# A change to a kernel

A Trainium2 kernel in raw Bass. Each change is traced through the code before it is run; then its result is given, and at the end why.

## The inputs

From the reference program:

~~~python
D_MODEL = 1024
BATCH = 1
SEQ = 512
DEPTH = 2
GRID_W = 64
CTX_LEN = 256
EPS = 1e-6
ATTN_Q_BLOCK = 128
NA_HEADS = 4
NA_HEAD_DIM = 64
NA_WIN_H = 8
NA_WIN_W = 16
NA_WIDTH = NA_HEADS * NA_HEAD_DIM
MLA_HEADS = 4
MLA_Q_RANK = 256
MLA_KV_RANK = 128
MLA_NOPE_DIM = 64
MLA_ROPE_DIM = 32
MLA_V_DIM = 64
MLA_WIDTH = MLA_HEADS * MLA_V_DIM
ROPE_THETA = 10000.0
GLA_HEADS = 4
GLA_DK = 64
GLA_DV = 128
GLA_KW = GLA_HEADS * GLA_DK
GLA_VW = GLA_HEADS * GLA_DV
GLA_GATE_RANK = 16
GLA_TAU = 16.0
GLA_CHUNK = 64
N_BRANCH = 3
N_EXPERTS = 16
EXPERT_FF = 1024
EC_CAPACITY = 2
IN_SIZES = (NA_WIDTH, NA_WIDTH, NA_WIDTH,
            MLA_Q_RANK, MLA_KV_RANK, MLA_ROPE_DIM,
            GLA_KW, GLA_KW, GLA_VW, GLA_GATE_RANK, GLA_GATE_RANK, GLA_VW,
            D_MODEL, D_MODEL, D_MODEL)
D_IN = sum(IN_SIZES)
kernel_name = 'hybrid_na_mla_gla_ec_diffusion_block'
_drawn_inputs = setup_inputs
def setup_inputs(seed: int = 0) -> dict:
    key = jax.random.key(seed)
    ks = iter(jax.random.split(key, 32))
    def nrm(shape, std):
        return jax.random.normal(next(ks), shape, jnp.float32) * std
    def gain(shape):
        return 1.0 + nrm(shape, 0.02)
    D = D_MODEL
    return {
        'x': nrm((BATCH, SEQ, D), 1.0),
        'c': nrm((BATCH, D), 1.0),
        'ctx': nrm((BATCH, CTX_LEN, D), 1.0),
        'c_ctx': nrm((D,), 1.0),
        'ada_w': nrm((DEPTH, D, 6 * D), 0.5 * D ** -0.5),
        'ada_b': nrm((DEPTH, 6 * D), 0.01),
        'norm1': gain((DEPTH, D)),
        'norm2': gain((DEPTH, D)),
        'w_in': nrm((DEPTH, D, D_IN), D ** -0.5),
        'na_rpb': nrm((DEPTH, NA_HEADS, 2 * NA_WIN_H - 1, 2 * NA_WIN_W - 1), 0.1),
        'mla_q_norm': gain((DEPTH, MLA_Q_RANK)),
        'mla_w_uq': nrm((DEPTH, MLA_Q_RANK, MLA_HEADS * (MLA_NOPE_DIM + MLA_ROPE_DIM)), MLA_Q_RANK ** -0.5),
        'mla_kv_norm': gain((DEPTH, MLA_KV_RANK)),
        'mla_w_ukv': nrm((DEPTH, MLA_KV_RANK, MLA_HEADS * (MLA_NOPE_DIM + MLA_V_DIM)), MLA_KV_RANK ** -0.5),
        'gla_w_af': nrm((DEPTH, GLA_GATE_RANK, GLA_KW), GLA_GATE_RANK ** -0.5),
        'gla_b_af': 1.0 + nrm((DEPTH, GLA_KW), 0.5),
        'gla_w_ab': nrm((DEPTH, GLA_GATE_RANK, GLA_KW), GLA_GATE_RANK ** -0.5),
        'gla_b_ab': 1.0 + nrm((DEPTH, GLA_KW), 0.5),
        'gla_o_norm': gain((DEPTH, GLA_DV)),
        'w_br_a': nrm((DEPTH, NA_WIDTH, D), NA_WIDTH ** -0.5),
        'w_br_b': nrm((DEPTH, MLA_WIDTH, D), MLA_WIDTH ** -0.5),
        'w_br_c': nrm((DEPTH, GLA_VW, D), GLA_VW ** -0.5),
        'w_out': nrm((DEPTH, D, D), D ** -0.5),
        'moe_router': nrm((DEPTH, D, N_EXPERTS), D ** -0.5),
        'moe_w_gate': nrm((DEPTH, N_EXPERTS, D, EXPERT_FF), D ** -0.5),
        'moe_w_up': nrm((DEPTH, N_EXPERTS, D, EXPERT_FF), D ** -0.5),
        'moe_w_down': nrm((DEPTH, N_EXPERTS, EXPERT_FF, D), EXPERT_FF ** -0.5),
        'final_norm': gain((D,)),
    }
def setup_inputs(seed=0):
    import zlib
    import numpy as np
    out = dict(_drawn_inputs(seed))
    spreads = {}
    factors = {'ada_b': 4.844,
     'norm1': 7.158,
     'norm2': 6.112,
     'na_rpb': 8.0,
     'mla_q_norm': 8.0,
     'mla_kv_norm': 8.0,
     'gla_o_norm': 8.0,
     'final_norm': 3.116}
    for name, (base, spread) in spreads.items():
        noise = np.random.default_rng([zlib.crc32(name.encode()), seed]).standard_normal(out[name].shape)
        drawn = base * np.exp(spread * noise) if base else spread * noise
        out[name] = __import__('jax').numpy.asarray(drawn.astype(out[name].dtype))
    for name, factor in factors.items():
        out[name] = (out[name] * factor).astype(out[name].dtype)
    return out
~~~

## The kernel

This version passes the check below. Parts that the changes do not touch are left out, as marked.

~~~python
from contextlib import ExitStack
import numpy as np
import concourse.bass as bass
from concourse import mybir
F32 = mybir.dt.float32
F32R = mybir.dt.float32r
ALU = mybir.AluOpType
ACT = mybir.ActivationFunctionType
AX_X = mybir.AxisListType.X
P = 128
D = 1024
KD = D // P
SEQ, CTX = 512, 256
TOK = SEQ + CTX
NT = TOK // P
CT = CTX // P
DEPTH = 2
# ... lines 18 to 28 left out
E = 16
CAPL, CAPC = 2 * SEQ // E, 2 * CTX // E
GE = 4
# ... lines 32 to 36 left out
PAIR_SLOTS = 8
SLOTS_OF = (PAIR_SLOTS + 3, PAIR_SLOTS + 4)
# ... lines 39 to 45 left out
PAIR_LOADS = [(j, matrix, kp) for what, j, kp in PAIR_STEPS for matrix in (("gate", "up") if what == "gu" else ("down",))]
PER_TURN = len(PAIR_LOADS)
# ... lines 48 to 70 left out
K_ID, K_TRI, K_IOTA, K_WIN, K_COS, K_SIN, K_ONE, K_ROW = 0, 128, 384, 448, 512, 640, 768, 896
# ... lines 72 to 101 left out
def hybrid_kernel(nc, a, out):
    ctx = ExitStack()
    with ctx:
# ... lines 105 to 108 left out
        def sems(name):
            return [sem(f"{name}{l}") for l in range(DEPTH)]
# ... lines 111 to 114 left out
        with (nc.sbuf_tensor("oT", [P, KD, TOK], F32) as oT, nc.sbuf_tensor("ring", [P, 2, 16 * KB], F32) as ring,
# ... lines 116 to 135 left out
        st = sb("st", [P, 64])
# ... lines 137 to 146 left out
        oTf = oT[:, :, :].rearrange("p a b -> p (a b)")
# ... lines 148 to 150 left out
        def carve(flat, kb, *dims):
            n = int(np.prod(dims))
            v = flat[:, int(kb * KB):int(kb * KB) + n]
            if len(dims) == 1:
                return v
            names = "abcd"[:len(dims)]
            return v.rearrange(f"p ({' '.join(names)}) -> p {' '.join(names)}",
                               **{c: d for c, d in zip(names, dims)})
        ar = arena[:, :]
# ... lines 160 to 163 left out
        ones = cst[:, K_ONE:K_ONE + P]
        xn1 = carve(ar, 0, NT, D)
        xn2 = carve(oTf, 0, NT, D)
# ... lines 167 to 170 left out
        ada_w = {"na": [carve(ar, 32, KD, 256), carve(ar, 40, KD, 256)], "mla": [carve(ar, 44, KD, 256), carve(ar, 57, KD, 256)]}
        first_w = [carve(oTf, 0, KD, 512)] + [carve(ar, 24 + 16 * i, KD, 512) for i in range(3)]
# ... lines 173 to 184 left out
        softp = [carve(oTf, 0, TOK), carve(ar, 60, TOK)]
        g_log = [carve(oTf, 3, TOK), carve(ar, 63, TOK)]
        b_cum = [carve(oTf, 6, TOK), carve(ar, 66, TOK)]
        e_pos = [carve(oTf, 9, TOK), carve(ar, 69, TOK)]
        e_neg = [carve(oTf, 12, TOK), carve(ar, 72, TOK)]
        k_end = [carve(oTf, 15, TOK), carve(ar, 75, TOK)]
        aT = carve(oTf, 18, TOK)
        scan_keep = carve(ar, 89, TOK)
        decay = sb("decay", [P, 2, 2, NCH])
        naqT, nakT = carve(oTf, 0, 2, TOK), carve(oTf, 6, 2, TOK)
# ... lines 195 to 229 left out
        aff, slot = carve(hTf, 21, NT, E), carve(hTf, 21.5, NT, E)
        p_raw = [carve(ar, 8 * i, 2, D) for i in range(PAIR_SLOTS)]
        p_raw = [p_raw + [carve(oTf, 8 * i, 2, D) for i in range(3)],
                 p_raw + [carve(x_flat, 0, 2, D), carve(oTf, 0, 2, D), carve(ar, 74, 2, D), carve(ar, 82, 2, D)]]
        def raw_pair(l, g, i):
            return p_raw[l][(g * PER_TURN + i) % SLOTS_OF[l]]
        p_hidT, p_xg = carve(ar, 64, KD, CAPL), carve(ar, 66, KD, GE, CAPL)
        c_hidT, c_xg, c_act = carve(ar, 64, KD, ROWS), carve(ar, 67, KD, GE, ROWS), carve(ar, 79, 3, 512)
        fin_row = carve(ar, 90, D)
        fin = carve(ar, 4, SEQ // P, D)
        ps = [ctx.enter_context(nc.psum_tensor(f"ps{i}", [P, 512], F32)) for i in range(8)]
        rpb_scratch = [nc.dram_tensor(f"rpb_scratch{l}", [H * 15, PADW], F32, kind="Internal").ap()
                       for l in range(DEPTH)]
# ... lines 243 to 249 stand in the diff
            return sum(ADA[n] for n in names[:names.index(stage)])
        def ada_late(stage):
            return range(ada_first(stage), ada_first(stage) + ADA[stage])
        def ada_events(stage, point, points):
            h0, n, events = ada_first(stage), ADA[stage] * KD, []
# ... lines 255 to 258 left out
            if point == points - 1:
                events.append((h0 + ADA[stage] - 1, None))
            return events
        def unit_events(stage, u, place):
            u -= UNITS_AHEAD
            h = ada_first(stage) + u
            if not 0 <= u < ADA[stage]:
                return []
            return {"early": [(h, k) for k in range(KD)], "last": [(h, None)]}.get(place, [])
# ... lines 268 to 281 stand in the diff
            return pair_in[LATE_SLOTS[i - 3]], 16 * (1 + LATE_SLOTS[:i - 3].count(LATE_SLOTS[i - 3]))
        def ada_home(h):
            if h < ada_first("na"):
                return first_w[h // 2][:, :, 256 * (h % 2):256 * (h % 2) + 256]
            return ada_w["na" if h < ada_first("mla") else "mla"][h % 2]
        def chunk_parts(m):
            w = sum(width for _, width in CHUNKS[m])
            return [carve(flat, at + 8 * (m % 2), KD, w) for flat, at in ((ringf, 0), (ring_r, 16), (ring_r, 0))]
        def chunk_count(l, m):
            return 16 * (l * sum(len(c) for c in CHUNKS[m % 2::2]) + sum(len(c) for c in CHUNKS[m % 2:m + 1:2]))
        def segments(l):
            return (LAT, CX) if l < DEPTH - 1 else (LAT,)
        def q_tiles(l):
            return list(range(NT)) if l < DEPTH - 1 else list(range(CT, NT))
# ... lines 296 to 321 left out
        MIX_AT = ([("na", u, place) for u in range(24) for place in (0, 1)] + [("lat", t, place) for t in range(NT) for place in (0, 1)]
                  + [("mla", u, place) for u in range(18) for place in (0, 1)],
                  [("na", u, place) for u in range(16) for place in ((0, 1) if u % 3 == 0 else (0,))]
                  + [("lat", t, place) for t in range(1, NT - 1) for place in (0, 1)]
                  + [("mla", u, place) for u in range(14) for place in ((0, 1) if u % 3 == 0 and u < 12 else (0,))])
        def mix_half(l, stage, u, place):
            return divmod(MIX_AT[l].index((stage, u, place)), 2) if (stage, u, place) in MIX_AT[l] else None
        def mix_ended(l, stage, u):
            for place in (0, 1):
                at = mix_half(l, stage, u, place)
# ... lines 332 to 334 left out
        def mix_bank(l, stage, i):
            if stage == "lat":
# ... lines 337 to 343 left out
        def chunk_end(l, m):
            return sum(job[0] <= m for job in all_jobs(l))
# ... lines 346 to 348 left out
        def split_behind(l, n):
            chunks = [job[0] for job in all_jobs(l)]
            m = chunks[n]
            return m + 1 if m and m + 1 < len(CHUNKS) and n == chunks.index(m) + (chunks.count(m) > 2) else None
        def behind_job(l, name, i):
            if name == "gqk":
                return [("z", u) for u, at in enumerate(((2, 3, 7), (2, 3, 5))[l]) if at == i]
# ... lines 356 to 366 left out
        def first_job(l, name):
            js = projections(l)
            return sum(len(js[g]) for g in ORDER[:ORDER.index(name)])
# ... lines 370 to 377 left out
        x_kept = sem("x_kept")
        p_hi_ok, p_lo_ok = sem("p_hi_ok"), sem("p_lo_ok")
        h_hi_ok, h_raw_ok, h_lo_ok = sem("h_hi_ok"), sem("h_raw_ok"), sem("h_lo_ok")
        ada_up, ada_copied, ada_turned, ada_raw = sem("ada_up"), sem("ada_copied"), sem("ada_turned"), sem("ada_raw")
# ... lines 382 to 416 left out
        pair_in, p_used = [sem(f"pair_in{i}") for i in range(PAIR_SLOTS)] + first_and_pair_in, sem("p_used")
# ... lines 418 to 423 left out
        ye_ok, sc_up, x_ok = sem("ye_ok"), sem("sc_up"), sem("x_ok")
# ... lines 425 to 428 left out
        NJ = [sum(len(v) for v in projections(l).values()) for l in range(DEPTH)]
        NSEG = [len(segments(l)) for l in range(DEPTH)]
        NQ = [len(q_tiles(l)) for l in range(DEPTH)]
        UNITS = [H * n for n in NQ]
        NORMS = [n for l in range(DEPTH) for n in (NT, NQ[l])] + [SEQ // P]
        CTX_NORMS = [n for l in range(DEPTH) for n in (1, NSEG[l] - 1)]
# ... lines 435 to 443 left out
        def gather_banks(g):
            return 2 if g else 3
        def slot_bank(g, p):
            return 5 if g else 5 + p
        def slot_row(g, j):
            at = 3 + GE * (g % 2) + j
            return row_at[:, at:at + 1]
        def x_back(ti):
# ... lines 452 to 458 stand in the diff
            return slice(t * P, (t + 1) * P)
        def jobs_done(eng, l, name):
            n = last_job(l, name)
            eng.wait_ge(proj_act, before("proj_act", l) + (n + 1) // 2)
            eng.wait_ge(proj_dve, before("proj_dve", l) + n // 2)
        def units(l):
            return [(h, t) for pair in range(0, H, 2) for t in q_tiles(l) for h in (pair, pair + 1)]
        def order(d):
            c = list(range(CTX // C)), list(range(CTX // C, NCH))
            return c[0] + c[1] if d == 0 else c[0][::-1] + c[1][::-1]
        KV_STEPS = NCH - 1
        def before(name, l):
            if name in ATTENTION:
                return sum(ATTENTION[name](i // 2) for i in range(l))
            return sum(COUNTS[name](i) if callable(COUNTS[name]) else COUNTS[name] for i in range(l))
        ATTENTION = {n: lambda l: UNITS[l] for n in ("s_up", "s_max", "s_exp", "p_up", "p_dve", "sum_ok")}
        ATTENTION |= {"p_act": lambda l: H * (NT - CT), "p_lat": lambda l: H * (NT - CT), "o_up": lambda l: UNITS[l] // 2, "o_ok": lambda l: UNITS[l] // 2}
        TURNS = E // GE
# ... lines 477 to 509 left out
        COUNTS = {
# ... lines 511 to 521 left out
            "sel_ok": TURNS, "selT_up": lambda l: 2 * TURNS * l, "selT_ok": lambda l: 2 * TURNS * l,
            "xg_up": KD * TURNS, "xg_sum_ok": lambda l: (KD if l else KD - len(XG_DVE)) * TURNS, "p_used": PER_TURN * TURNS,
            "lg_up": 2, "gu_silu": 2 * E, "hid_ok": 2 * E, "hidT_up": 2 * E, "hidT_act": 2 * E, "ye_ok": 2 * E, "turn_own": lambda l: (2 + l) * TURNS,
            "sc_up": lambda l: 2 * (TURNS + 1) * NQ[l] * l, "x_ok": lambda l: 2 * (TURNS + 1) * NQ[l] * l,
# ... lines 526 to 535 left out
        def _(sp):
# ... lines 537 to 545 left out
            def ada_load(stage, h):
                if h >= ada_first(stage) + 2:
                    sp.wait_ge(ada_up, h - 1)
                elif stage == "na":
# ... lines 550 to 554 left out
            def late_load(h):
                c0 = 256 * (h % 24)
                sp.dma_start(late_home(h), a["ada_w"][1][:, c0:c0 + 256].rearrange("(k p) n -> p k n", p=P)).then_inc(late_there(h)[0], 16)
            def route_loads():
                for h in ada_late("route")[:3]:
                    late_load(h)
                sp.wait_ge(y_up, 2 * NQ[0])
                for h in ada_late("route")[3:10]:
                    late_load(h)
                sp.wait_ge(y_ok, 2 * NQ[0])
                late_load(ada_late("route")[10])
                for h in ada_late("route")[11:]:
                    sp.wait_ge(ada_up, h - 7)
                    late_load(h)
# ... lines 569 to 574 left out
            def chunks_and_rows(l):
# ... lines 576 to 592 left out
                for stage in ("na", "lat", "mla"):
                    for u in range(NT if stage == "lat" else UNITS[l]):
                        if l == 0 and stage != "lat" and u < ADA[stage]:
                            ada_load(stage, ada_first(stage) + u)
                        i = mix_ended(l, stage, u)
# ... lines 598 to 601 left out
            def pair_loads(l, g):
                for i, (j, matrix, kp) in enumerate(PAIR_LOADS):
                    n = g * PER_TURN + i
                    if n >= SLOTS_OF[l]:
                        sp.wait_ge(p_used, before("p_used", l) + PAIR_SLOTS + (n + 1 - SLOTS_OF[l]))
                    if l == 0 and n == PAIR_SLOTS:
                        sp.wait_ge(xn2_out, 16 * NT)
                        sp.wait_ge(lg_up, 1)
                    if l == 0 and n < PAIR_SLOTS:
                        sp.wait_ge(ada_up, ada_late("route")[3 + max(i for i, slot in enumerate(LATE_SLOTS) if slot == n)] + 1)
                    if l == 0 and n == LOADS_AHEAD:
                        sp.wait_ge(rows_in, 48)
                    if l == 0 and n == SLOTS_OF[l]:
                        for t in range(NT):
                            sp.dma_start(x_acc[t * P:(t + 1) * P, :], x_sb[:, t, :]).then_inc(x_kept, 16)
                    src = a["moe_w_" + matrix][l, bass.ds(g * GE + j, 1), kp * 256:kp * 256 + 256, :]
                    sp.dma_start(raw_pair(l, g, i), src.rearrange("e (k p) n -> p (e k) n", p=P)
                                 ).then_inc(pair_in[n % SLOTS_OF[l]], 16)
            def merge_load(l, j):
# ... lines 621 to 630 left out
                for done in mix_stored:
                    sp.wait_ge(done, before("mix_stored", l) + 8 * sum(job[3] <= j | 1 for job in mix_jobs(l)))
# ... lines 633 to 637 left out
            for l in range(DEPTH):
# ... lines 639 to 647 left out
                out_load(l, 1)
                if l == 0:
                    route_loads()
                sp.wait_ge(y_ok, before("y_ok", l) + 2 * NQ[l])
                for t in range(NT if l == 0 else 0):
                    sp.wait_ge(xn_ok, NORMS[0] + t + 1)
# ... lines 654 to 659 stand in the diff
            sp.wait_ge(stored, 16 * (SEQ // P))
        @block.gpsimd
        def _(pool):
            nc.gpsimd.memset(mst[:, :, :], 1.0)
            nc.gpsimd.memset(router[:, KD, :], 0.0).then_inc(p_used, PAIR_SLOTS)
            def rows_fetched(g):
# ... lines 666 to 670 left out
            def rows_added(g, j):
                pool.wait_ge(ye_ok, g * 8 + 2 * j + 2)
# ... lines 673 to 684 left out
            for l in range(DEPTH):
# ... lines 686 to 689 left out
                if l:
                    pool.wait_ge(ye_ok, before("ye_ok", l))
                nc.gpsimd.memset(w_decay[0:2 * RANK, :, :], 0.0).then_inc(gate_zero, 1)
                pool.wait_ge(gate_zero, before("gate_zero", l) + 1)
                for d, name in enumerate(("gla_w_af", "gla_w_ab")):
# ... lines 695 to 706 left out
                for i, (_, _, seg, j, b) in enumerate(mix_jobs(l)):
                    if 2 * i == sum(at[0] == "na" for at in MIX_AT[l]):
# ... lines 709 to 713 left out
                if l == 0:
# ... lines 715 to 717 left out
                    pool.wait_ge(x_kept, 16 * NT)
                    for g in range(TURNS):
                        rows_added(g, 0)
                        if g + 1 < TURNS:
# ... lines 722 to 724 left out
            pool.wait_ge(y_ok, before("y_ok", DEPTH))
# ... lines 726 to 728 left out
        def _(pe):
            mm, tr = nc.tensor.matmul, nc.tensor.transpose
            def modulation_products(events):
                for h, k in events:
                    alone = h >= ada_first("na")
# ... lines 734 to 739 left out
                    if k == 0:
                        pe.wait_ge(ada_zero, ada_zeroed(h))
                        if h >= 2:
                            pe.wait_ge(ada_raw, h if alone else h - 1)
                    if alone and k == 0:
                        pe.wait_ge(ada_in[h % 2], 16 * ((h - ada_first("na")) // 2 + 1))
# ... lines 746 to 762 left out
            def late_turned(h):
                pe.wait_ge(ada_copied, h + 1)
                pe.wait_ge(ada_raw, h)
# ... lines 766 to 768 left out
            def late_products(hs):
                for i, h in enumerate(hs):
                    late_product(h)
                    if i:
                        late_turned(h - 1)
                late_turned(hs[-1])
# ... lines 775 to 785 left out
            def project_step(l, name, i, k, bank):
# ... lines 787 to 795 left out
                for at, (stationary, moving) in enumerate(parts):
# ... lines 797 to 805 left out
            def mix_steps(l, stage, u, place):
                at = mix_half(l, stage, u, place)
# ... lines 808 to 812 left out
                to, cols = mix_bank(l, stage, i)[:, 0:seg.stop - seg.start], slice(c0, c0 + P)
                for k in range(KD // 2 * half, KD // 2 * (half + 1)):
                    if k == 0:
                        split_there(l, NJ[l] + i)
                        first = i == 0 or MIX_AT[l][2 * i][0] != MIX_AT[l][2 * i - 1][0]
                        if i > (0 if l == 0 or first else 1):
                            pe.wait_ge(mix_copied, before("mix_copied", l) + (i if l == 0 or first else i - 1))
                    for n, (w, h) in enumerate(((w_hi, h_hi), (w_hi, h_lo), (w_lo, h_hi))):
# ... lines 821 to 823 left out
            def norm_and_first_jobs(l):
                s, done = 2 * l, 2 * KD * l
                def turned(k):
                    if k >= 2:
                        pe.wait_ge(h_hi_ok, done + 2 * (k - 2) + 2)
                        pe.wait_ge(h_raw_ok, done + 2 * (k - 2) + 2)
                    for t in range(CT, NT):
                        last = tr(ps[2 + k % 2][:, tile(t - CT)], xn1[:, t, tile(k)], ident)
                    last.then_inc(hl_up, 1)
                    for t in range(CT):
# ... lines 834 to 840 stand in the diff
                split_there(l, 0)
                if l:
                    kept_running(ps[0], 2)
                for k in range(KD):
                    pe.wait_ge(h_lo_ok, KD * l + k + 1)
                    for n, (name, i) in enumerate((("ga", 0), ("ga", 1), ("gqk", 0), ("gqk", 1))):
# ... lines 847 to 849 left out
            def kept_running(bank, n):
                for _ in range(n):
                    mm(bank[:, :], ident, cst[:, 0:512], start=True, stop=True)
            def norm_transposes(l):
                s = 2 * l + 1
                if l == 0:
                    pe.wait_ge(mod_late, 1)
                    late_products(ada_late("route")[:3])
                else:
                    kept_running(ps[6], 5)
                pe.wait_ge(xn_ok, sum(NORMS[:s + 1]))
# ... lines 861 to 886 left out
            def modulation(l):
                pe.wait_ge(cst_in, 16)
                pe.wait_ge(vec_in, before("vec_in", l) + 160)
                if l:
                    pe.wait_ge(ye_ok, before("ye_ok", l))
                tr(ps[1][:, 0:R_ALL], vecs[0:R_ALL, :], ident[0:R_ALL, 0:R_ALL]).then_inc(vecs_up, 1)
                if l == 0:
                    pe.wait_ge(silu_ok, 1)
                    modulation_products(ada_events("first", 0, 1))
                    pe.wait_ge(ada_raw, ADA["first"])
# ... lines 897 to 910 left out
            def decay_logits(l, u):
# ... lines 912 to 915 left out
                for i, seg in enumerate((LAT, CX)):
# ... lines 917 to 996 left out
            def attention(l, i):
# ... lines 998 to 1055 left out
                stage = ("na", "mla")[i]
# ... lines 1057 to 1114 left out
            def merge(l):
                q = 0
                for j in range(KD):
                    for si, seg in enumerate(segments(l)):
                        size = seg.stop - seg.start
                        for b, kts in enumerate(BRANCH_TILES):
# ... lines 1121 to 1124 left out
                            for k in kts:
# ... lines 1126 to 1128 left out
                                for i, (w, x) in enumerate(((hi, oT_hi), (hi, oT_lo), (lo, oT_hi))):
# ... lines 1130 to 1135 left out
                for half in range(2):
                    hi, lo = out_hi_at[half], out_low(half)
                    for t in q_tiles(l):
                        if q >= 4:
                            pe.wait_ge(y_ok, before("y_ok", l) + q - 3)
                        for n, k in enumerate(range(KD) if half else OUT_K):
# ... lines 1142 to 1145 left out
                            for i, (y, w) in enumerate(((y_hi, hi), (yT_lo, hi), (y_hi, lo))):
# ... lines 1147 to 1157 left out
            def gate_row_product(l, n):
# ... lines 1159 to 1161 left out
                mm(ps[n % 2][:, :], ones, diag.rearrange("p a b -> p (a b)"), start=True, stop=True).then_inc(grow_up, 1)
            def route(l):
                if l == 0:
                    late_product(ada_late("route")[3])
# ... lines 1166 to 1170 left out
                if l == 0:
                    late_product(ada_late("route")[4])
                    late_turned(ada_late("route")[3])
                pe.wait_ge(aff_ok, before("aff_ok", l) + 1)
                for t in q_tiles(l):
                    bank, r, at = (ps[1], 0, t - CT) if t >= CT else (ps[2], 0, t)
                    last = tr(bank[r:r + E, tile(at)], aff[:, t, :], ident)
                last.then_inc(affT_up, 1)
                if l == 0:
                    for h in ada_late("route")[5:]:
                        late_product(h)
# ... lines 1182 to 1188 stand in the diff
                for t in q_tiles(l):
                    r, at = (0, t - CT) if t >= CT else (32, t)
                    last = tr(ps[3 if t >= CT else 4][:, t * E:(t + 1) * E], slotT[r:r + E, tile(at)], ident[r:r + E, r:r + E])
                last.then_inc(slot_up, 1)
            def pair_arrived(l, g, i):
                n = g * PER_TURN + i
                slot = n % SLOTS_OF[l]
                pe.wait_ge(pair_in[slot], 16 * (slot_landings(l, slot) + n // SLOTS_OF[l] + 1))
            def experts_in_groups(l):
                GATHER_AT = ((0, 1), (2, 3), (4, 5), (6, 7))
                def gate_up(g, j, first, final):
                    for kp in range(4):
# ... lines 1201 to 1204 left out
                        for kk in range(2):
                            k = 2 * kp + kk
                            for r, w in enumerate((gate[:, kk, 0:512], up[:, kk, 0:512], gate[:, kk, 512:1024])):
                                if g and (j, k, r) == (0, 0, 2):
                                    pe.wait_ge(ye_ok, before("ye_ok", l) + g * 8 - 1)
# ... lines 1210 to 1213 left out
                        last.then_inc(p_used, 2)
# ... lines 1215 to 1217 left out
                def down(g, j, gathers=False):
# ... lines 1219 to 1221 left out
                    if 0 < j < GE - 1:
                        pe.wait_ge(ye_ok, before("ye_ok", l) + g * 8 + 2 * j)
                    first_half, second_half, rest = down_banks(j)
                    for kp in range(4):
# ... lines 1226 to 1240 left out
                        last.then_inc(p_used, 1)
                def hidden_turned(g, j):
                    pe.wait_ge(hid_ok, before("hid_ok", l) + g * 8 + (2 * j + 2))
                    if g and j == 0:
                        pe.wait_ge(ye_ok, before("ye_ok", l) + g * 8)
                    for b, rows in enumerate((c_act[0:ROWS, 0, :], g_hid[0:ROWS, :])):
# ... lines 1247 to 1266 left out
                def turn(g, first, final):
                    pe.wait_ge(*scaled_by(g, KD - 2))
                    pe.wait_ge(*scaled_by(g, KD - 1))
                    gate_up(g, 0, first, final)
                    if first:
                        kept_running(ps[3], 4)
                    hidden_turned(g, 0)
                    for j in range(1, GE):
                        gate_up(g, j, first, final)
# ... lines 1276 to 1282 left out
                kept_running(ps[3], 6)
                for dt in range(KD):
                    gather(0, dt)
                pe.wait_ge(weights_ok, 1)
                pe.wait_ge(row_at_ok, 4)
                turn(0, True, False)
# ... lines 1289 to 1295 stand in the diff
                def gate_up(g, n):
                    _, j, kp = PAIR_STEPS[n]
                    i = PAIR_LOADS.index((j, "gate", kp))
                    if kp == 0 and j >= 2:
                        pe.wait_ge(hid_ok, before("hid_ok", l) + g * 8 + (2 * (j - 2) + 2))
                    pair_arrived(l, g, i)
# ... lines 1302 to 1312 left out
                    last.then_inc(p_used, 2)
                def down(g, n):
                    _, j, kp = PAIR_STEPS[n]
                    i = PAIR_LOADS.index((j, "down", kp))
                    if kp == 0:
                        pe.wait_ge(hidT_act, before("hidT_act", l) + g * GE + (j + 1))
                        if j:
                            pe.wait_ge(ye_ok, before("ye_ok", l) + g * 8 + 2 * j)
# ... lines 1321 to 1328 left out
                    last.then_inc(p_used, 1)
# ... lines 1330 to 1347 left out
                def selection_turned(g, first):
                    pe.wait_ge(sel_ok, before("sel_ok", l) + g + 1)
                    if not first:
# ... lines 1351 to 1355 left out
                def scatter(g, q):
                    if q == 0:
                        pe.wait_ge(ye_ok, before("ye_ok", l) + g * 8 + 8)
# ... lines 1359 to 1365 left out
                def last_scatter(p, q):
                    m = p * nq + q
                    if q == 0:
                        pe.wait_ge(ye_ok, before("ye_ok", l) + (TURNS - 1) * 8 + 4 * p + 4)
                        pe.wait_ge(selT_ok, before("selT_ok", l) + (TURNS - 1) * 2 + 2)
                    if m >= 2:
                        pe.wait_ge(x_ok, before("x_ok", l) + (TURNS - 1) * nq + (m - 1))
                    t, cols = q_tiles(l)[q // 2], slice(512 * (q % 2), 512 * (q % 2) + 512)
                    mm(ps[6 + q % 2][:, :], selT_l[:, p, tile(t - CT)], ye_l[:, p, cols], start=True, stop=True).then_inc(sc_up, 1)
                def turn(g, first, final):
                    if not first:
                        pe.wait_ge(xg_sum_ok, before("xg_sum_ok", l) + g * KD + KD)
                    for n, (what, j, kp) in enumerate(PAIR_STEPS):
                        if first and n < 4:
# ... lines 1380 to 1385 left out
                        if not first and n < nq:
                            scatter(g - 1, n)
                        if n == PAIR_SEL:
                            selection_turned(g, first)
# ... lines 1390 to 1396 left out
                for g in range(1, TURNS - 1):
# ... lines 1398 to 1421 left out
        def _(act):
# ... lines 1423 to 1450 left out
            def square(s, ti, junk):
                t = NT - NORMS[s] + ti
                do(junk[:, t - (CT if s == 2 * DEPTH else 0), :], x_sb[:, t, :], ACT.Square, accum_out=st[:, t:t + 1]).then_inc(nrm_ss, 1)
            def rooted(s, ti):
                t = NT - NORMS[s] + ti
                act.wait_ge(nrm_ms, sum(NORMS[:s]) + ti + 1)
                do(st[:, 16 + t:17 + t], st[:, 8 + t:9 + t], ACT.Sqrt).then_inc(nrm_root, 1)
# ... lines 1458 to 1474 left out
            def modulated_high(l):
                for k in range(KD):
                    for i, (up, seg, bank) in enumerate(((hl_up, LAT, ps[2 + k % 2]), (hc_up, CX, ps[4 + k % 2]))):
                        act.wait_ge(up, KD * 2 * l + k + 1 if i == 0 else KD * sum(CTX_NORMS[:2 * l]) + k + 1)
# ... lines 1479 to 1482 left out
            def late_copied(h):
                act.wait_ge(ada_up, h + 1)
                act.wait_ge(ada_turned, h)
                do(ada_row[0:ADA_ROWS, :], late_sums(h)[0][0:ADA_ROWS, :], ACT.Copy).then_inc(ada_copied, 1)
            def late_kept(h):
                act.wait_ge(ada_turned, h + 1)
                m = 2 * (h % 24)
                do(modT[1][:, m:m + 2, :], late_sums(h)[1].rearrange("p (c s) -> p c s", s=2), ACT.Copy).then_inc(ada_raw, 1)
            def late_rows(hs):
                for h in hs:
                    late_copied(h)
                    late_kept(h - 1)
            def latents_squared(l, u):
# ... lines 1496 to 1506 left out
                if u == NT:
                    act.wait_ge(mla_ms, before("mla_ms", l) + 1)
                    do(mst[:, 2, :], mst[:, 1, :], ACT.Sqrt).then_inc(mla_root, 1)
            def attention(l, i):
# ... lines 1511 to 1513 left out
                def exps(u):
# ... lines 1515 to 1524 left out
                    do(prob[:, u % 2, CX], ps[2 * (u % 2) + 1][:, 0:CTX], ACT.Exp, bias=st[:, c + 2:c + 3],
                       accum_out=st[:, c + 4:c + 5]).then_inc(s_exp, 1)
                def copy(u):
                    if us[u][1] < CT:
                        return
                    act.wait_ge(p_lat, before("p_lat", idx) + sum(t >= CT for _, t in us[:u + 1]))
# ... lines 1531 to 1541 left out
            def grouped(l):
                def silu(g, j):
                    act.wait_ge(p_used, before("p_used", l) + g * PER_TURN + pair_used("gu", j))
# ... lines 1545 to 1550 left out
                def hidden_copied(g, j):
                    if j:
                        act.wait_ge(p_used, before("p_used", l) + g * PER_TURN + pair_used("down", j - 1))
# ... lines 1554 to 1564 left out
                def weights_kept(g):
                    act.wait_ge(row_at_ok, 4 * g + 4)
                    if g >= 2:
                        act.wait_ge(ye_ok, before("ye_ok", l) + (g - 1) * 8)
# ... lines 1569 to 1594 left out
            def paired(l):
                def silu(g, j):
                    act.wait_ge(p_used, before("p_used", l) + g * PER_TURN + pair_used("gu", j))
# ... lines 1598 to 1601 left out
                def hidden_copied(g, j):
                    if j:
                        act.wait_ge(p_used, before("p_used", l) + g * PER_TURN + pair_used("down", j - 1))
# ... lines 1605 to 1631 left out
            for l in range(DEPTH):
                if l == 0:
# ... lines 1634 to 1636 left out
                    act.wait_ge(p_used, PAIR_SLOTS)
# ... lines 1638 to 1658 left out
                def decays(u):
# ... lines 1660 to 1662 left out
                    do(e_pos[u % 2], b_cum[u % 2], ACT.Exp, scale=1.0 / 16).then_inc(g_exp, 1)
                    do(e_neg[u % 2], b_cum[u % 2], ACT.Exp, scale=-1.0 / 16).then_inc(g_exp, 1)
# ... lines 1665 to 1698 left out
                def roots(ti):
                    act.wait_ge(go_ms, before("go_ms", l) + ti + 1)
                    do(stm[:, 2, 0:H], stm[:, 1, 0:H], ACT.Sqrt).then_inc(go_root, 1)
# ... lines 1702 to 1792 left out
                        rooted(s2, ti - 1)
                    if ti < 2 * NSEG[l]:
                        gate_copied(2 * NSEG[l] + ti)
                rooted(s2, NQ[l] - 1)
                if l == 0:
                    late_copied(ada_late("route")[0])
# ... lines 1799 to 1804 stand in the diff
                act.wait_ge(aff_sh, before("aff_sh", l) + 1)
                do(aff[:, q0:NT, :], aff[:, q0:NT, :], ACT.Exp).then_inc(aff_exp, 1)
                if l == 0:
# ... lines 1808 to 1813 stand in the diff
            v = nc.vector
            own = [0]
            def link(ins):
                own[0] += 1
                ins.then_inc(dve_own, 1)
                dve.wait_ge(dve_own, own[0])
# ... lines 1820 to 1835 left out
            def mix_taken(l, stage, u):
                i = mix_ended(l, stage, u)
# ... lines 1838 to 1844 left out
                v.tensor_copy(mix_out[i % 2][:, 0:size], mix_bank(l, stage, i)[:, 0:size]).then_inc(mix_copied, 1)
                if split_behind(l, NJ[l] + i) is not None:
                    chunk_low(l, split_behind(l, NJ[l] + i))
            def mean(s, ti):
                t = NT - NORMS[s] + ti
                dve.wait_ge(nrm_ss, sum(NORMS[:s]) + ti + 1)
                v.tensor_scalar(st[:, 8 + t:9 + t], st[:, t:t + 1], 1.0 / D, EPS, ALU.mult, ALU.add).then_inc(nrm_ms, 1)
            def scaled(s, ti):
                t = NT - NORMS[s] + ti
                dve.wait_ge(nrm_root, sum(NORMS[:s]) + ti + 1)
                link(v.reciprocal(st[:, 24 + t:25 + t], st[:, 16 + t:17 + t]))
                if s == 2 * DEPTH:
                    v.scalar_tensor_tensor(fin[:, ti, :], x_sb[:, t, :], st[:, 24 + t:25 + t], fin_row, ALU.mult, ALU.mult).then_inc(fin_ok, 1)
                else:
                    v.tensor_scalar((xn2 if s % 2 else xn1)[:, t, :], x_sb[:, t, :], st[:, 24 + t:25 + t], None, ALU.mult).then_inc(xn_ok, 1)
# ... lines 1860 to 1868 left out
            def modulation_rows(events):
                for h, k in events:
# ... lines 1871 to 1875 left out
                    if k is None:
# ... lines 1877 to 1879 left out
                        v.tensor_reduce(modT[h // 24][:, m:m + 2, :], groups, AX_X, ALU.add).then_inc(ada_raw, 1)
# ... lines 1881 to 1892 left out
            def modulate(l):
                s = 2 * l + 1
                if CTX_NORMS[s]:
                    for k in range(KD):
                        dve.wait_ge(hc_up, KD * sum(CTX_NORMS[:s]) + k + 1)
# ... lines 1898 to 1901 left out
            def modulated_low(l):
                for k in range(KD):
                    for i, (seg, bank) in enumerate(((LAT, ps[2 + k % 2]), (CX, ps[4 + k % 2]))):
# ... lines 1905 to 1934 left out
            def attention(l, i):
# ... lines 1936 to 1938 left out
                def maxima(u):
# ... lines 1940 to 1945 left out
                    if t < CT:
                        v.tensor_reduce(st[:, c + 2:c + 3], cx[:, 0:CTX], AX_X, ALU.max, negate=True).then_inc(s_max, 1)
# ... lines 1948 to 1955 left out
                    v.tensor_reduce(st[:, c + 2:c + 3], st[:, c:c + 2], AX_X, ALU.max, negate=True).then_inc(s_max, 1)
# ... lines 1957 to 1961 left out
                def inverted(u):
# ... lines 1963 to 1969 left out
                    v.tensor_scalar(sum_diag[:, u % 2, :], ident, st[:, c + 6:c + 7], None, ALU.mult).then_inc(sum_ok, 1)
# ... lines 1971 to 1996 left out
            def grouped(l):
# ... lines 1998 to 2006 left out
                def results(g, j):
                    dve.wait_ge(p_used, before("p_used", l) + g * PER_TURN + pair_used("down", j))
# ... lines 2009 to 2018 left out
                    kept(own, slice(0, 512), first_half[own, :], (own, 0, 0)).then_inc(ye_ok, 1)
                    kept(own, slice(512, 768), second_half[own, 0:256], (own, 0, 512))
                    kept(slice(0, 32), slice(768, 1024), second_half[other, 0:256], (other, 0, 768))
                    kept(slice(32, 64), slice(768, 1024), first_half[other, 0:256], (other, 1, 768)).then_inc(ye_ok, 1)
                def one_hot(g, first):
                    if not first:
                        dve.wait_ge(slots_up, 3 * g)
                    v.tensor_copy(turn_s[:, 0, :, :], slot[:, :, bass.ds(g * GE, GE)]).then_inc(turn_own, 1)
# ... lines 2027 to 2077 left out
            def paired(l):
# ... lines 2079 to 2086 left out
                def results(g, j):
                    dve.wait_ge(p_used, before("p_used", l) + g * PER_TURN + pair_used("down", j))
                    r = 64 * (j % 2)
                    for half in range(2):
                        cols = slice(512 * half, 512 * half + 512)
                        v.tensor_tensor(ye_l[r:r + 64, j // 2, cols], ps[5][64 * half:64 * half + 64, :],
                                        gate5[64 * half:64 * half + 64, cols], ALU.mult).then_inc(ye_ok, 1)
                def one_hot(g, first):
                    if not first:
                        dve.wait_ge(selT_up, before("selT_up", l) + g * 2)
                    v.tensor_copy(turn_s[:, 0, q0:NT, :], slot[:, q0:NT, bass.ds(g * GE, GE)]).then_inc(turn_own, 1)
# ... lines 2098 to 2113 left out
                def last_added(p, q):
                    t, cols = q_tiles(l)[q // 2], slice(512 * (q % 2), 512 * (q % 2) + 512)
                    dve.wait_ge(sc_up, before("sc_up", l) + (TURNS - 1 + p) * nq + (q + 1))
# ... lines 2117 to 2137 left out
                dve.wait_ge(small_in, before("small_in", DEPTH) + 16)
# ... lines 2139 to 2145 left out
            for l in range(DEPTH):
# ... lines 2147 to 2150 left out
                if l == 0:
# ... lines 2152 to 2155 left out
                    late = events.index((ADA["first"] - 2, 0))
# ... lines 2157 to 2159 left out
                dve.wait_ge(ada_raw, (ADA["first"], 32)[l])
# ... lines 2161 to 2306 left out
                dve.wait_ge(ada_raw, (ada_first("route"), 48)[l])
# ... lines 2308 to 2421 left out
                v.tensor_copy(slot[:, CT:NT, :], ps[3][:, CT * E:NT * E].rearrange("p (t e) -> p t e", e=E)).then_inc(slot_ok, 1)
# ... lines 2423 to 2440 left out
~~~

## The check

Each version is built for the chip and then run in the instruction-level simulator with its race detector on. The run must end, and the outputs must be finite and agree with the reference within bounds. A version can fail by a data race, a semaphore race, a deadlock, NaN or inf, wrong values, a read of memory that it has not written, or a refusal by the build. The simulator fills memory that was never written with NaN and refuses most reads of bytes that still belong to an earlier tile. The race detector takes semaphore waits and drains, with what follows from them, as order. Queue order serves between TensorE's matmuls and transposes, except in the row-tile case below; on another engine it does not order a compute instruction's write after an earlier compute instruction's read, whatever the distance. It also counts as data races, when nothing orders them, two engines on one PSUM bank and 32-partition quadrant, reads included; two matmuls from different row tiles of one tiling mode into one bank and quadrant; and two Pool instructions in which different Q7 cores both read or both write the same 16 partitions, the cores being counted from each operand's start partition. A wait on an engine's compute instruction covers its earlier compute instructions. Most reads of SBUF or PSUM bytes last written under another tensor's name are refused, padding included.

## Change 1, to the kernel above

~~~diff
--- before.py
+++ after.py
@@ -243,7 +243,7 @@
         mix_spill = [nc.dram_tensor(f"mix_spill{l}", [KD, P, 3, TOK], F32, kind="Internal").ap() for l in range(DEPTH)]
         xn2_spill = nc.dram_tensor("xn2_spill", [TOK, D], F32, kind="Internal").ap()
         x_acc = nc.dram_tensor("x_acc", [TOK, D], F32, kind="Internal").ap()
-        ADA = {"first": 8, "na": 20, "mla": 7, "route": 13}
+        ADA = {"first": 8, "na": 20, "mla": 1, "route": 13, "edge": 6}
         UNITS_AHEAD, LOADS_AHEAD = 2, 5
         def ada_first(stage):
             names = list(ADA)
@@ -268,14 +268,21 @@
         def ada_bank(h):
             return ps[7] if h >= ada_first("na") else ps[2 + h % 2]
         def ada_zeroed(h):
-            return 1 + sum(h >= ada_first(stage) for stage in list(ADA)[1:])
+            return 1 + sum(h >= ada_first(stage) for stage in ("na", "mla", "route"))
         def late_sums(h):
             return ps[6 + h % 2][:, 0:256], ps[0][:, 0:4]
         LATE_SLOTS = (0, 1, 2, 4, 5, 6, 7, 3, 0, 1)
         def late_home(h):
+            if h >= ada_first("edge"):
+                slot = edge_slot(h)
+                return carve(ar, 8 * slot, KD, 256) if slot < PAIR_SLOTS else carve(oTf, 8 * (slot - PAIR_SLOTS), KD, 256)
             i = h - ada_first("route")
             return carve(hTf, 8 * i, KD, 256) if i < 3 else carve(ar, 8 * LATE_SLOTS[i - 3], KD, 256)
+        def edge_slot(h):
+            return (TURNS * PER_TURN + h - ada_first("edge")) % SLOTS_OF[0]
         def late_there(h):
+            if h >= ada_first("edge"):
+                return pair_in[edge_slot(h)], 16 * (slot_landings(DEPTH - 1, edge_slot(h)) - (1 if edge_slot(h) < NT else 0))
             i = h - ada_first("route")
             if i < 3:
                 return w_in[i], 48 * slot_count(0, KD - 1, W_SLOTS) + 16
@@ -452,7 +459,8 @@
             return pair_in[ti], 16 * slot_landings(DEPTH - 1, ti)
         def slot_landings(l, slot):
             loads = sum(len(range(slot, TURNS * PER_TURN, slots)) for slots in SLOTS_OF[:l] if slot < slots)
-            return loads + max(1, LATE_SLOTS.count(slot)) + (1 if l and slot < NT else 0)
+            late = l * [edge_slot(h) for h in ada_late("edge")].count(slot)
+            return loads + max(1, LATE_SLOTS.count(slot)) + late + (1 if l and slot < NT else 0)
         def slot_count(l, j, slots):
             return sum(1 for k in range(KD) if k % slots == j % slots) * l + j // slots + 1
         def tile(t):
@@ -654,6 +662,9 @@
                     sp.dma_start(xn2_spill[t * P:(t + 1) * P, :], xn2[:, t, :]).then_inc(xn2_out, 16)
                 for g in range(0, TURNS):
                     pair_loads(l, g)
+                for i, h in enumerate(ada_late("edge") if l == 0 else ()):
+                    sp.wait_ge(p_used, before("p_used", l) + PAIR_SLOTS + TURNS * PER_TURN + i + 1 - SLOTS_OF[l])
+                    late_load(h)
             for ti in range(SEQ // P):
                 sp.wait_ge(fin_ok, ti + 1)
                 sp.dma_start(out[0][ti * P:(ti + 1) * P, :], fin[:, ti, :]).then_inc(stored, 16)
@@ -834,7 +845,7 @@
                         last = tr(ps[4 + k % 2][:, tile(t)], xn1[:, t, tile(k)], ident)
                     last.then_inc(hc_up, 1)
                 if l:
-                    kept_running(ps[0], 24)
+                    kept_running(ps[0], 9)
                 pe.wait_ge(xn_ok, sum(NORMS[:s + 1]))
                 turned(0)
                 turned(1)
@@ -1182,7 +1193,7 @@
                         late_turned(h - 1)
                     late_turned(ada_late("route")[-1])
                     kept_running(ps[5], 3)
-                    pe.wait_ge(ada_raw, 48)
+                    pe.wait_ge(ada_raw, ada_first("edge"))
                 else:
                     kept_running(ps[6], 15)
                 pe.wait_ge(top_ok, before("top_ok", l) + 1)
@@ -1289,7 +1300,8 @@
                 for g in range(1, TURNS - 1):
                     turn(g, False, False)
                 turn(TURNS - 1, False, True)
-                kept_running(ps[0], 7)
+                pe.wait_ge(ye_ok, before("ye_ok", l + 1) - 2)
+                late_products(ada_late("edge"))
             def experts_paired(l):
                 nq = 2 * NQ[l]
                 gelu_banks = [[ps[0], ps[1]], [ps[2], ps[3]]]
@@ -1799,6 +1811,7 @@
                     late_rows(ada_late("route")[1:3])
                     late_kept(ada_late("route")[2])
                 modulate(l)
+                do(st[:, 62:63], ones[:, 0:1], ACT.Exp)
                 if l == 0:
                     late_copied(ada_late("route")[3])
                     late_rows(ada_late("route")[4:5])
@@ -1808,6 +1821,11 @@
                     late_rows(ada_late("route")[5:])
                     late_kept(ada_late("route")[-1])
                 (grouped if l < DEPTH - 1 else paired)(l)
+                if l < DEPTH - 1:
+                    late_copied(ada_late("edge")[0])
+                    late_rows(ada_late("edge")[1:])
+                    late_kept(ada_late("edge")[-1])
+                    do(st[:, 63:64], ones[:, 0:1], ACT.Sqrt)
                 scattered_rows_squared(l, xn1 if l < DEPTH - 1 else fin)
         @block.vector
         def _(dve):
~~~

### Trace

1. Hunks in order.
 - ADA: "mla" goes 7→1, and a new stage "edge" gets 6. The total stays 48.
 - `ada_zeroed` now names na, mla and route.
 - `late_home`, `edge_slot` and `late_there` map edge blocks to expert weight slots in `ar`/`oTf` and to `pair_in`.
 - `slot_landings` counts the edge landings.
 - SP: six waits on `p_used`, each followed by a `late_load`.
 - PE, layer 1: `kept_running(ps[0], 24)` becomes 9.
 - PE, `route`: the `ada_raw` wait goes 48→42.
 - PE, end of the grouped experts: the filler on ps[0] becomes a `ye_ok` wait plus `late_products(edge)` (ps[6], ps[7], ps[0][:, 0:4]).
 - ACT: a dummy Exp into st[:, 62:63].
 - ACT: edge copies after `grouped`, and a dummy Sqrt into st[:, 63:64].

2. Stage starts are first 0, na 8, mla 28, route 29, edge 42. Route formerly began at 35. Both 29 and 35 are odd, so `ps[6 + h % 2]` keeps its pattern. Layer 1 needs h≥24 in `late_load`, and 29 satisfies that. DVE waits for `ada_raw` 32 before layer 1's first modulation, and blocks 24..31 are finished in route. Its later wait is 48, which includes the edge blocks. At layer 0 the DVE wait is 29, and layer 0 needs only blocks 0..23. These counts hold.

3. Is route's slot reuse intact? Index 11 is h=40. `sp.wait_ge(ada_up, h - 7)` asks for 33, which is the product of h=32 (index 3, slot 0). h=41 asks for 34, which is h=33 in slot 1. Both match `LATE_SLOTS`.

4. Edge slots: TURNS*PER_TURN = 4*48 = 192, and 192 % 11 = 5, so blocks 42..47 use slots 5..10. Each block is 8*256 floats, the size of a `[2, D]` pair. Slots 5, 6, 7 lie at `ar` 40, 48, 56, and slots 8, 9, 10 at `oTf` 0, 8, 16. SP's first wait is 8+192+1-11 = 190. That covers load 181, the last user of slot 5 (181 % 11 = 5). The last wait is 195, and `p_used` reaches 200, so no wait is unreachable and the previous weights are consumed first. `xn1` junk covers `ar` 0..24, clear of these slots.

5. Landing counts: slot 5 has 17 layer-0 loads (5..181), one route load, one edge load and one x reload. `slot_landings(1, 5)` = 20, so the edge wait is 16*19 = 304 and `x_back(5)` gives 320. Slot 6 has 17+1+1 = 19, and slot 8 has 17+1+1 = 19. The arithmetic is right and layer 1's later waits shift with it.

6. Could the x reload on `pair_in[5]` meet the 304 wait in place of the edge load? The Trainium skill's DMA page states that two DMAs in flight on one semaphore can fill each other's count. PE waits for 304 only after `ye_ok` 30. Pool's last `rows_added` waits for `ye_ok` 32, which DVE posts without needing the edge products. The issuing lines of the reload are left out, so its remaining waits cannot be read. This stays a suspicion of a semaphore race.

7. Products: `late_products([42..47])` runs product 42, product 43, turned 42, product 44, turned 43, and so on. Product 44 rewrites ps[6] after `ada_copied` ≥ 43, so block 42's sum has been copied. `late_turned(h)` waits for `ada_raw` ≥ h, so writing ps[0] for h follows ACT's read of h-1. ACT order is copied 42, copied 43, kept 42, up to copied 47, kept 46, kept 47. Copied 43 waits for `ada_turned` 43, produced after copied 42, so there is no cycle. The banks of expert 3's down results are in left-out lines. `ye_ok` 30 covers experts 0..2 of the last turn only.

8. The route wait: after turned(41) PE waits for `ada_raw` 42, which is ACT's `late_kept(41)`, the read of ps[0][:, 0:4]. Waiting for 48 there would deadlock, so 42 is correct and it protects later writers of ps[0].

9. What protects ps[0] after the edge stage? `late_turned(47)` waits for `ada_copied` 48 and `ada_raw` 47, then transposes into ps[0]. ACT's `late_kept(47)` waits for `ada_turned` 48, reads `late_sums(h)[1]` = ps[0][:, 0:4], and posts `ada_raw` 48. PE leaves `experts_in_groups` with no wait for 48.

10. Following PE onward: `modulation(1)` waits for `cst_in`, `vec_in` and `ye_ok` 32, then transposes into ps[1]. Its wait on `ada_raw` for ADA["first"] is under `if l == 0`. None of these follows ACT's last read: `ye_ok` is DVE's, and `vec_in` is a load's. Lines 897 to 910 are left out. Then `norm_and_first_jobs(1)` defines `turned` and runs `if l: kept_running(ps[0], 9)`, each matmul writing ps[0][:, :]. Only afterwards comes `pe.wait_ge(xn_ok, ...)`, the first printed wait downstream of ACT's squares.

11. Formerly ps[0] had no ACT reader this late, because all `ada_raw` was collected in `route`, and `ye_ok` covered DVE. The new reader makes ps[0] a live bank. The matmuls write the same columns in all quadrants, so both the overwrite and the bank access are unordered against ACT. The PSUM page of the Trainium skill describes a TensorE write beside a ScalarE read of one bank and quadrant as a collision. PE queue order gives nothing against ACT.

12. The dummy activations are legal `[P, 1]` SBUF operations. `ones` comes from the loaded constants, and the two results feed no printed read. Whether attention's `c + 6` reaches column 62 is in left-out lines; a value written there outside attention would be rewritten before its use.

13. Weighing: block counts, homes and slot reuse close. Two orders remain open. ACT's read of ps[0] for block 47 against layer 1's ps[0] fillers has no closing line in print. The shared `pair_in[5]` depends on an unseen issuer. The first is the better supported, so the forecast is a data race on PSUM bank 0. The semaphore race is the alternative, and a hidden wait on PE in `modulation` would be what lets the version pass.

Verdict before the run: it fails with a data race (chance of passing: 33 in 100).

### Result

The version failed with a data race.

~~~text
PsumBankConflict: PSUM bank conflict (core 0): Activation READ(ps0) and the earlier PE WRITE(ps0) both use PSUM bank 0, partitions 0-31, and nothing orders them: the earlier instruction is PE instruction #7830 and engine Activation is only synchronized with PE instructions through #7820.
Prior Instruction I-10537 :  PE Matmult out=[dt.float32@ps0_set:[[512, 128], [1, 512]]] in=[dt.float32@cst_set:[[902, 128], [1, 512]], dt.float32@cst_set:[[902, 128], [1, 128]]] start_tensor_calc=True stop_tensor_calc=True tile_size=(128, 128) tile_position=(0, 0) 
Current Instruction I-16933 : ACT Activation wait:S[ada_turned]>=48 out=[dt.float32@modT1_set+92:[[96, 128], [1, 4]]] in=[dt.float32@ps0_set:[[512, 128], [1, 4]], 0, 1, 0] func=ActivationFunctionType.Copy  update:S[ada_raw]++1
  F
~~~

## Trying a fix

Step 9 found this, and steps 10 and 11 carry it on: PE #7830 is a layer 1 filler matmul on ps0, and ACT's `ada_turned` >= 48 instruction is `late_kept(47)`, raising `ada_raw` to 48. PE must wait for that count; doing so directly after the edge products covers every later ps[0] writer, not just the filler.

~~~diff
--- before.py
+++ after.py
@@ -1303,4 +1303,5 @@
                 pe.wait_ge(ye_ok, before("ye_ok", l + 1) - 2)
                 late_products(ada_late("edge"))
+                pe.wait_ge(ada_raw, ada_first("edge") + ADA["edge"])
             def experts_paired(l):
                 nq = 2 * NQ[l]
~~~

The count is 42 + 6 = 48, and ACT reaches it needing only `ada_turned` 48, which PE has already posted, so no cycle arises. The wait orders block 47's read before every later PE write to bank 0. The remaining risks are the x reload sharing `pair_in[5]` with the edge wait for 304, whose issuer is not printed, and layer 1 faults hidden by the early stop. Passing is more likely than not. Chance of passing: 70 in 100.

The patched version failed with a semaphore race.

~~~text
SemaphoreRace: SP (I-654) increments semaphore 227:pair_in5 from 304 to 320 and is not ordered after PE (I-10437)'s wait for it >= 304, which can be met by SP (I-633) (incremented it to 304) and also by this update: on hardware the wait may pass after either.
~~~

### A second try, on top of the first

The run shows that the PSUM fault is gone and a second one, suspected in step 6, now shows. Block 42 has `edge_slot` 5, so `late_there` makes PE wait for `pair_in5` >= 304, the count SP's edge load I-633 completes. SP's I-654 raises it to 320, the count `x_back(5)` returns, so it is likely the x reload issued on a left-out line of SP. Nothing puts that increment after PE's wait or after the edge load's landing. `late_load(h)` on a semaphore shared with x tile 5 set this off. SP must not go on until PE's wait has passed. `late_copied(h)` waits for `ada_up` h + 1, so `ada_up` 43 shows that product 42 ran. The other edge slots, 6 to 10, are not below NT = 6, so one wait after the edge loads is enough.

~~~diff
--- before.py
+++ after.py
@@ -666,4 +666,6 @@
                     sp.wait_ge(p_used, before("p_used", l) + PAIR_SLOTS + TURNS * PER_TURN + i + 1 - SLOTS_OF[l])
                     late_load(h)
+                if l == 0:
+                    sp.wait_ge(ada_up, ada_first("edge") + 1)
             for ti in range(SEQ // P):
                 sp.wait_ge(fin_ok, ti + 1)
~~~

PE raises `ada_up` to 43 only after its wait for 304, so whatever SP issues later in program order follows that wait. No cycle is visible: all layer 0 expert weights and edge blocks are already issued, and product 42 needs only these and `ye_ok` 30. The risks are that the reload I-654 stands before the new wait, which its number after I-633 makes unlikely, and faults in layer 1 not yet reached. Chance of passing: 79 in 100.

The patched version passed the check.

The last run confirms both waits together; neither was tested alone to a pass, and the patched version was not run on a chip. The patch cures both faults. It holds back all of SP's layer 1 loads until product 42, though the race named one increment; a wait just before that increment would hold less. The second try's "SP must not go on until PE's wait has passed" is stricter than the rule: SP could also have waited for the edge load to land, `pair_in[5]` at 304, before issuing the reload. PE also gives up running `modulation(1)` beside block 47's copy. That the x reload comes after the new wait, and that product 42's wait for 304 precedes its `ada_up`, was guessed from left-out lines.

## Why change 1 failed

Before the change, `pe.wait_ge(ada_raw, 48)` in `route` covered the last block's copy, so the fillers at the layer boundary met no pending ACT read of a block's sums. The deciding rule is in the first message and in the Trainium skill's PSUM page. A chip could raise the `PSUM_COLLISION` error, or copy wrong values into `modT[1]`.

The second fault has its own rule. An increment that a wait for at least a count did not count is safe if it is ordered after the wait, or after the increments that the wait counted. The increment beyond the edge load had neither order, though SP issued both, because one DMA's issue does not wait for an earlier one's landing. Before the change no edge load used that semaphore. SP's wait for product 42 supplies the first of the two orders.

The trace in hindsight. The forecast of a data race was right, and steps 9 to 11 decided it: they name block 47's ACT read, the missing PE wait for 48 and the `ps[0]` fillers.

Step 2 is false in "blocks 24..31 are finished in route": blocks 24..27 belong to `na` and 28 to `mla`, so only 29..31 are route blocks.

These counts recompute: 190 and 195 for the SP waits, 304 and 320 for slot 5.

Step 6 held its semaphore race as a suspicion because the reload lines are left out. The first try's run confirmed it once the PSUM fault was gone, so step 13's "alternative" was a second fault in the same version, and a hidden wait in `modulation` alone would not have let it pass. The patched version keeps the shared semaphore and orders SP after product 42. Steps 7, 10 and 12 also named left-out lines.

To carry over. When a deferred stage adds another engine's read of a PSUM bank and an earlier wait is lowered to match, check that the bank's next TensorE write is ordered after the final read, filler matmuls included. Where the stage's loads share a semaphore with a later DMA, check that the later DMA's increment is ordered after the wait on those loads, or after the landings which that wait counts.
